# A change to a kernel

A Trainium2 kernel in raw Bass. Each change is traced through the code before it is run; then its result is given, and at the end why.

## The inputs

From the reference program:

~~~python
D_MODEL = 1024
BATCH = 1
SEQ = 512
DEPTH = 1
D_CONV = D_MODEL
CONV_WIDTH = 3
MLA_HEADS = 8
QK_NOPE = 128
QK_ROPE = 64
V_HEAD = 128
Q_LORA = 256
KV_LORA = 128
ROPE_THETA = 10000.0
Q_BLOCK = 128
MEM_LEN = 256
MEM_HEADS = 4
MEM_HEAD_DIM = D_MODEL // MEM_HEADS
N_EXPERTS = 16
EXPERT_FF = 1024
CAPACITY_FACTOR = 2
EPS = 1e-6
IN_COLS = 3 * D_CONV + Q_LORA + KV_LORA + QK_ROPE + 2 * D_MODEL
CHUNK = 64
N_META = 16
POOL_WIDTH = 512
POOL_GROUPS = 4
POOL_GROUP_DIM = POOL_WIDTH // POOL_GROUPS
POOL_WINDOWS = (2, 4, 8, 16)
GLA_HEADS = 4
GLA_DK = 64
GLA_DV = 128
GLA_KEY = GLA_HEADS * GLA_DK
GLA_VAL = GLA_HEADS * GLA_DV
GLA_GATE_RANK = 16
GLA_TAU = 16.0
D_FF = 4 * D_MODEL
IN_SIZES = (POOL_WIDTH, GLA_KEY, GLA_KEY, GLA_VAL, GLA_VAL, GLA_GATE_RANK, D_MODEL, D_MODEL)
N_IN = sum(IN_SIZES)
IN_SPLITS = [int(s) for s in np.cumsum(IN_SIZES)[:-1]]
_drawn_inputs = setup_inputs
def setup_inputs(seed=0):
    out = dict(first_inputs(seed))
    for name, value in second_inputs(seed + 1).items():
        if name != "x":
            out[name + "_2"] = value
    return out
def setup_inputs(seed=0):
    import zlib
    import numpy as np
    out = dict(_drawn_inputs(seed))
    spreads = {}
    factors = {'conv_b': 3.412,
     'q_norm_g': 8.0,
     'kv_norm_g': 8.0,
     'b_gate': 6.712,
     'norm_mem_g': 8.0,
     'norm_memkv_g': 8.0,
     'norm_moe_g': 3.392,
     'b_gate_2': 4.665,
     'gla_norm_2': 4.116}
    for name, (base, spread) in spreads.items():
        noise = np.random.default_rng([zlib.crc32(name.encode()), seed]).standard_normal(out[name].shape)
        drawn = base * np.exp(spread * noise) if base else spread * noise
        out[name] = __import__('jax').numpy.asarray(drawn.astype(out[name].dtype))
    for name, factor in factors.items():
        out[name] = (out[name] * factor).astype(out[name].dtype)
    return out
~~~

## The kernel

This version passes the check below. Parts that the changes do not touch are left out, as marked.

~~~python
from contextlib import ExitStack
import concourse.bass as bass
from concourse import mybir
import numpy as np
F32 = mybir.dt.float32
F32R = mybir.dt.float32r
I32 = mybir.dt.int32
ALU = mybir.AluOpType
ACT = mybir.ActivationFunctionType
AX_X = mybir.AxisListType.X
P = 128
D = 1024
KT = D // P
S = 512
TT = S // P
EPS = 1e-6
UC = 256
# ... lines 18 to 21 left out
QKH = NOPE + ROPE
PAIRS = HEADS // 2
# ... lines 24 to 29 stand in the diff
META = 16
CHUNK = 64
LK = 64
# ... lines 33 to 40 left out
_at = 0
for _name, _n in VEC_SIZES:
# ... lines 43 to 51 left out
U0 = {}
_at = 0
for _name, _n in STREAM:
    U0[_name] = _at
    _at += _n
MIXED = [("mix", 0), ("mix", 1), ("mk", 0), ("mix", 2), ("mk", 1), ("mix", 3), ("mk", 2), ("mk", 3),
# ... lines 58 to 64 stand in the diff
HALVES = (10, 11, 12, 13, 92, 93, 94, 95)
def cuts(g):
# ... lines 67 to 75 left out
X_BASE = {"mem": 0, "moe": KT, "fin1": KT + KT * EPAIRS}
X_BASE["mix2"] = X_BASE["fin1"] + KT
# ... lines 78 to 84 stand in the diff
for _name in (["v0", "v1", "vm0", "v2", "v3", "vm1"]
              + [f"a{i}" for i in range(8)] + [f"r{i}" for i in range(4)]
              + [f"ga{i}" for i in range(8)] + [f"gb{i}" for i in range(8)]):
    Z[_name] = len(Z) + 1
OGN = {_name: _i + 1 for _i, _name in enumerate(
# ... lines 90 to 104 left out
        self.sem, self.count, self.at = sem, 0, {}
        self.tile, self.banks = None, {}
    def mark(self, ins, label):
        ins.then_inc(self.sem, 1)
        self.banks[label] = self.tile
        self.count += 1
        self.at[label] = self.count
def build(nc, t, out):
    with ExitStack() as ctx:
# ... lines 114 to 116 left out
        def place(name, shape, dtype, offset):
            return nc.alloc_sbuf_tensor_at(name, shape, dtype, offset=offset)
        at = [base]
        def fixed(name, shape, dtype=F32):
# ... lines 121 to 127 left out
        w_hi01 = fixed("w_hi01", [P, 2, 8 * UC], F32R)
        w_lo01 = fixed("w_lo01", [P, 2, 8 * UC], F32R)
        X = fixed("X", [P, KT, S])
        ident = fixed("ident", [P, P])
        ones = fixed("ones", [P, P])
# ... lines 133 to 135 left out
        sq = fixed("sq", [P, 4, S])
# ... lines 137 to 153 left out
        R = at[0]
        assert R + 124 * 1024 <= base + size, (R, base + size)
        K = 1024
# ... lines 157 to 176 left out
        qr_hi = place("qr_hi", [P, S], F32R, base + 8 * K)
        qr_lo = place("qr_lo", [P, S], F32R, base + 10 * K)
        kr_hi = place("kr_hi", [P, S], F32R, base + 12 * K)
        kr_lo = place("kr_lo", [P, S], F32R, base + 14 * K)
# ... lines 181 to 192 left out
        kr = place("kr", [P, S], F32, R + 102 * K)
# ... lines 194 to 196 left out
        MM_hi = place("MM_hi", [P, KT, MEM], F32R, R + 48 * K)
        MM_lo = place("MM_lo", [P, KT, MEM], F32R, R + 56 * K)
        mk_hi = place("mk_hi", [P, KT, MEM], F32R, R + 64 * K)
        mk_lo = place("mk_lo", [P, KT, MEM], F32R, R + 96 * K)
        mv_hi = place("mv_hi", [P, 2, D], F32R, R + 72 * K)
# ... lines 202 to 207 stand in the diff
        ew_a = place("ew_a", [P, 2, 8 * UC], F32, R + 80 * K)
        ew_e = place("ew_e", [P, 2, 8 * UC], F32, R + 108 * K)
        ew_b = place("ew_b", [P, 4, 8 * UC], F32, ew_at)
        ew_c = place("ew_c", [P, 4, 8 * UC], F32, R)
        ew_d = place("ew_d", [P, 2, 8 * UC], F32, R + 64 * K)
# ... lines 213 to 222 left out
        HF = place("HF", [P, KT, S], F32, R + 64 * K)
        XG = place("XG", [P, KT, P], F32, R + 96 * K)
        AT = place("AT", [P, KT, P], F32, R + 100 * K)
# ... lines 226 to 232 stand in the diff
        m8 = place("m8", [EXPERTS, 8], F32, R + 107 * K + 288)
# ... lines 234 to 248 left out
        def second(name, shape, dtype=F32):
# ... lines 250 to 258 left out
        v2 = second("v2", [P, TT, 512])
        aa_at = b2[0]
        AA = second("AA", [P, 4, TOK])
# ... lines 262 to 282 left out
        ST = [place("ST0", [P, 8, P], F32, t_at), place("ST1", [P, 8, P], F32, std_at)]
# ... lines 284 to 292 left out
        bank = [ctx.enter_context(nc.psum_tensor(f"bank{i}", [P, S], F32)) for i in range(8)]
        def sem(name):
            return ctx.enter_context(nc.semaphore(name))
# ... lines 296 to 308 left out
        sq_ready = sem("sq_ready")
        acc_ready = sem("acc_ready")
        std_ready = sem("std_ready")
        hn_ready = sem("hn_ready")
# ... lines 313 to 327 left out
        lat_ready = sem("lat_ready")
# ... lines 329 to 334 left out
        qrr_ready = sem("qrr_ready")
# ... lines 336 to 345 left out
        m_hi_ready = sem("m_hi_ready")
# ... lines 347 to 352 stand in the diff
        mem_lo_ready = sem("mem_lo_ready")
# ... lines 354 to 361 left out
        mpt_1 = sem("mpt_1")
# ... lines 363 to 368 stand in the diff
        aff_ready = sem("aff_ready")
# ... lines 370 to 408 left out
        st_ready = sem("st_ready")
        og_sq_ready = sem("og_sq_ready")
        og_std_ready = sem("og_std_ready")
        og_n_ready = sem("og_n_ready")
# ... lines 413 to 429 left out
        marks = Marks(pe_done)
        def memsq(k):
            return sq[:, k // 2, (k % 2) * MEM:(k % 2 + 1) * MEM]
# ... lines 433 to 465 left out
        w_tail = [[place("w4_hi", [P, 8 * UC], F32R, ew_at), place("w4_lo", [P, 8 * UC], F32R, ew_at + 16 * K)],
                  [place("w5_hi", [P, 8 * UC], F32R, base), place("w5_lo", [P, 8 * UC], F32R, base + 8 * K)],
                  [w_hi01[:, 1, :], w_lo01[:, 1, :]],
                  [place("w7_hi", [P, 8 * UC], F32R, R + 32 * K), place("w7_lo", [P, 8 * UC], F32R, R + 40 * K)]]
        def ff_slot(g, u, hi):
            if g == NFF - 1:
                x = w_tail[u][0 if hi else 1]
                return x if u == 2 else x[:, :]
# ... lines 474 to 481 stand in the diff
                return (raw, ew_f, ew_a, ew_e)[s][:, a:b, :]
# ... lines 483 to 507 left out
        def _(pe):
# ... lines 509 to 511 left out
            def tile(free):
                b = n_tile[0] % NB
                n_tile[0] += 1
                if pending[b] is not None:
                    pe.wait_ge(*pending[b])
                pending[b] = free
                marks.tile = bank[b]
                return bank[b]
# ... lines 520 to 528 left out
            def unit(u, kt=8):
                pe.wait_ge(w_lo_ready, u + 1)
                return [dense(w_slot(u, h), kt) for h in (True, False)]
            def dense_tiles(u, name, m0, n, rhs, free, kt=8, ready=None, first=0, count=2):
# ... lines 533 to 541 left out
                marks.at[("unit", u)] = marks.at[(name, m0 + count - 1)]
            def norm_sums(name, o=bank[4]):
# ... lines 544 to 554 stand in the diff
            pe.wait_ge(consts_in, 16 * N_CONST)
            pe.wait_ge(meta_act_ready, 1)
            for k in range(KT):
                ins = pe.matmul(bank[5][:, 0:META], ones[:, :], meta_sq[:, k, :], start=(k == 0), stop=(k == KT - 1))
# ... lines 559 to 588 left out
            def project_q(t, banks):
                pe.wait_ge(stage_in, 80 * t + 80)
                pe.wait_ge(lat_ready, 5 + t + 1)
# ... lines 592 to 616 left out
            for i in range(4):
                if i == 3:
                    pe.wait_ge(lat_ready, 4)
# ... lines 620 to 623 left out
                    for j in range(2):
                        if j == 1:
# ... lines 626 to 630 left out
                            pe.wait_ge(qrr_ready, 1)
# ... lines 632 to 695 left out
            for t in range(PAIRS):
                more = t + 1 < PAIRS
                pe.wait_ge(qk_lo_ready, 4 * t + 4)
                pe.wait_ge(qrr_ready, t + 1)
# ... lines 700 to 740 left out
                dense_tiles(U0["glog"] + i, "glog", 2 * i, S, H, lambda m: (gate_ready, m + 1))
# ... lines 742 to 751 stand in the diff
                for j in range(2):
                    o = tile((mkv_ready, 8 + 2 * i + j + 1))
                    for k in range(KT):
                        ins = mm3(o[:, 0:UC], [x[:, k, j * P:(j + 1) * P] for x in M],
# ... lines 756 to 763 left out
                    dense_tiles(u, "mk", 2 * i, MEM, M, lambda m: (mkv_ready, m + 1), ready=(mem_lo_ready, 0))
# ... lines 765 to 807 left out
            mem_turn(2)
# ... lines 809 to 821 stand in the diff
                for j in range(TT // per):
# ... lines 823 to 828 left out
            def token_sums(j):
                for tt in range(TT):
                    ins = pe.matmul(bank[4][:, tt:tt + 1], sq[:, j, tt * P:(tt + 1) * P], ones[:, 0:1],
                                    start=(j == 0 and tt == 0), stop=(j == 1 and tt == TT - 1))
                return ins
# ... lines 834 to 841 stand in the diff
                o = tile((x_ready, 8 + 6 + i + 1))
                for k in range(KT):
# ... lines 844 to 862 stand in the diff
            token_major(6, 2, 6)
# ... lines 864 to 1056 left out
            for half in range(2):
# ... lines 1058 to 1063 left out
                if half == 0:
                    pe.wait_ge(x_ready, x0 + 5)
                    pe.wait_ge(acc_ready, ACC_AT["mix2"] + 6)
# ... lines 1067 to 1113 left out
            pe.wait_ge(std_ready, NORMS.index("fin1") + 1)
# ... lines 1115 to 1119 left out
            def level(l):
# ... lines 1121 to 1123 left out
                for j in range(4):
# ... lines 1125 to 1128 left out
                    for i in range(4):
                        cp, hp = 2 * (j // 2) + i // 2, i % 2
# ... lines 1131 to 1158 left out
            def update(c):
                o = tile((st_ready, 4 * (c + 1) + 4))
                r = slice(0, META) if c < 0 else slice((c % 2) * CHUNK, (c % 2 + 1) * CHUNK)
                for hp in range(2):
                    kk = KDM[r, hp * P:(hp + 1) * P] if c < 0 else KDT[r, c // 2, hp * P:(hp + 1) * P]
                    vv = VMT[r, hp * 256:(hp + 1) * 256] if c < 0 else v2[r, c // 2, hp * 256:(hp + 1) * 256]
# ... lines 1165 to 1181 stand in the diff
                for h in hs:
                    pe.wait_ge(og_sq_ready, h + 1)
# ... lines 1184 to 1188 left out
            def head_roots(hs):
                for h in hs:
                    pe.wait_ge(og_n_ready, OGN[f"r{h}"])
                    if h == 3:
                        pe.wait_ge(og_n_ready, OGN["n0"])
# ... lines 1194 to 1281 left out
            def unit_one(g, u):
# ... lines 1283 to 1291 left out
                if s == 1:
                    pe.wait_ge(std_ready, NORMS.index("ffn") + 1)
# ... lines 1294 to 1329 left out
            def final_sums(half):
                pe.wait_ge(std_ready, n + half)
                for j in range(2):
                    if j:
                        pe.wait_ge(sq_ready, 8 * n + KT * half + KT)
                    else:
                        pe.wait_ge(acc_ready, ACC_AT["fin2"] + 6 * half + 6)
# ... lines 1337 to 1368 left out
        def done(eng, label):
            eng.wait_ge(pe_done, marks.at[label])
            return marks.banks.get(label)
        @block.scalar
        def _(act):
            def split_hi(u):
                act.wait_ge(raw_in[u % RAW], 16 * (u // RAW + 1))
# ... lines 1376 to 1382 stand in the diff
                for m in ms:
                    if m >= 4:
                        act.wait_ge(acc_ready, ACC_AT[name] + m - 3)
# ... lines 1386 to 1389 left out
                    act.activation(sq_of(name)[:, (m - 1) % 3 + 1 if m else 0, :], X[:, m, :], ACT.Square).then_inc(sq_ready, 1)
# ... lines 1391 to 1393 left out
            def his(name, ms=range(KT), dst=H_hi):
                n = HN_NORMS.index(name)
                for m in ms:
                    act.wait_ge(hn_ready, 8 * n + m + 1)
# ... lines 1398 to 1424 left out
            for m, src in enumerate([cqn[:, 0, :], cqn[:, 1, :], ckvn[:, :]]):
                act.activation(sq[:, m, :], src, ACT.Square).then_inc(lat_sq_ready, 1)
# ... lines 1427 to 1477 left out
            for t in range(PAIRS):
                more = t + 1 < PAIRS
# ... lines 1480 to 1517 left out
            for k in range(KT):
                act.activation(memsq(k), memx[:, k, :], ACT.Square).then_inc(mem_sq_ready, 1)
# ... lines 1520 to 1531 left out
            for n, (kind, i) in enumerate(MIXED):
                u = U0["mixed"] + n
                if kind == "mix":
                    split_hi(u + 2)
                    if i == 2:
                        squares("mem", range(6))
# ... lines 1538 to 1543 stand in the diff
                        dst = mk_hi[:, 2 * i + j, :]
# ... lines 1545 to 1552 stand in the diff
                if (kind, i) in MEM_NORM_AT:
                    his("mem", MEM_NORM_AT[(kind, i)])
# ... lines 1555 to 1668 left out
            for m in range(KT):
                act.wait_ge(x_ready, X_BASE["fin1"] + m + 1)
                act.activation(U_hi[:, m, META:TOK], X[:, m, :], ACT.Copy, scale=g12[:, m:m + 1]).then_inc(u_hi_ready, 1)
                act.activation(sqw[:, m, :], X[:, m, :], ACT.Square, scale=wq[:, m:m + 1]).then_inc(sq_ready, 1)
# ... lines 1673 to 1679 left out
            def normalised(ms):
                for m in ms:
                    act.wait_ge(hn_ready, 24 + m + 1)
# ... lines 1683 to 1690 left out
            def z_copy(label, name, dst, cols=None, rows=P, func=ACT.Copy, view=None, **kw):
                o = done(act, label)
                src = o[0:rows, 0:cols or S]
                if view:
                    src = src.rearrange("p (a b) -> p a b", a=view)
                act.activation(dst, src, func, **kw).then_inc(z_copied, 1)
# ... lines 1697 to 1743 left out
            act.activation(de[:, :, :], B2[:, :, META + CHUNK - 1:TOK:CHUNK], ACT.Exp).then_inc(qe_exp, 1)
# ... lines 1745 to 1757 left out
            def head_his(hs):
                for h in hs:
                    act.wait_ge(og_n_ready, OGN[f"n{h}"])
# ... lines 1761 to 1793 left out
            for i in range(4):
# ... lines 1795 to 1800 left out
                for j, m in enumerate((2 * i + 1, 2 * i)):
                    act.wait_ge(hn_ready, n + j + 1)
                    act.activation(C_hi[:, m, :], T[:, m % 2, :], ACT.Copy).then_inc(h_hi_ready, 1)
                act.wait_ge(hn_ready, n + 3)
# ... lines 1805 to 1857 left out
            for half in range(2):
                c = token_half(half)
                for m in range(KT):
                    if m >= 4:
                        act.wait_ge(acc_ready, ACC_AT["fin2"] + 6 * half + m - 3)
                    act.wait_ge(x_ready, X_BASE["fin2"] + KT * half + m + 1)
                    act.activation(sq[:, (m - 1) % 3 + 1 if m else 0, c], X[:, m, c], ACT.Square).then_inc(sq_ready, 1)
# ... lines 1865 to 1868 left out
        def _(dve):
            steps = [0]
            def link(ins):
                steps[0] += 1
                ins.then_inc(dve_step, 1)
                dve.wait_ge(dve_step, steps[0])
            def rest(dst, src, hi_part):
                return dve.tensor_tensor(out=dst, in0=src, in1=hi_part.bitcast(F32), op=ALU.subtract)
# ... lines 1877 to 1885 stand in the diff
                    s = sq_of(name)
                    dve.tensor_tensor(out=s[:, 0, :], in0=s[:, 0, :], in1=s[:, (m - 1) % 3 + 1, :],
                                      op=ALU.add).then_inc(acc_ready, 1)
# ... lines 1889 to 1907 left out
            dve.memset(ones[:, :], 1.0).then_inc(ones_set, 1)
# ... lines 1909 to 1947 left out
            for i in range(4):
                u = U0["conv"] + 3 * i
                split_lo(u + 2)
                if i == 0:
                    dve.wait_ge(lat_std_ready, 1)
                    link(dve.reciprocal(rstd[:, :], std[:, :]))
                    for k in range(2):
                        dve.scalar_tensor_tensor(out=cqn[:, k, :], in0=cqn[:, k, :], scalar=vec("q_norm_g", k),
                                                 in1=rstd[:, :], op0=ALU.mult, op1=ALU.mult).then_inc(lat_ready, 1)
                for m in (2 * i, 2 * i + 1):
# ... lines 1958 to 1968 left out
                    dve.scalar_tensor_tensor(out=y, in0=v[:, 2:S + 2], scalar=vec("conv_w", 16 + m), in1=y,
                                             op0=ALU.mult, op1=ALU.add).then_inc(conv_y_ready, 1)
# ... lines 1971 to 1980 left out
                split_lo(u + 4)
                if i == 0:
                    dve.wait_ge(lat_std_ready, 2)
# ... lines 1984 to 2001 stand in the diff
                dve.wait_ge(stage_in, 80 * t + 80)
                link(dve.tensor_copy(uq_hi[:, :, :], uq_w[:, :, :]))
                rest(uq_lo[:, :, :], uq_w[:, :, :], uq_hi[:, :, :]).then_inc(lat_ready, 1)
# ... lines 2005 to 2008 left out
            def keys(t, h):
# ... lines 2010 to 2016 stand in the diff
                    rotated(0)
# ... lines 2018 to 2049 left out
            for t in range(PAIRS):
                more = t + 1 < PAIRS
# ... lines 2052 to 2062 left out
                normal(t, 3)
                attended(t, 0)
# ... lines 2065 to 2075 stand in the diff
                    keys(t + 1, 1)
                gated(2 * t)
                gated(2 * t + 1)
# ... lines 2079 to 2085 stand in the diff
                    link(dve.tensor_tensor(out=G2[:, m, :], in0=o[:, :], in1=G2[:, m, :], op=ALU.mult))
                    dve.tensor_tensor(out=G1[:, m, :], in0=G1[:, m, :], in1=G2[:, m, :], op=ALU.add)\
# ... lines 2088 to 2094 left out
            for k in range(KT):
                dve.scalar_tensor_tensor(out=memx[:, k, :], in0=memx[:, k, :], scalar=vec("norm_memkv_g", k),
                                         in1=rstd[:, 0:MEM], op0=ALU.mult, op1=ALU.mult).then_inc(mem_n_ready, 1)
            for k in range(KT):
                dve.wait_ge(mem_hi_ready, k + 1)
                rest(MM_lo[:, k, :], memx[:, k, :], MM_hi[:, k, :]).then_inc(mem_lo_ready, 1)
# ... lines 2101 to 2110 stand in the diff
                        accumulate("mem", range(5, KT - 1))
                        dve.wait_ge(x_ready, KT)
                    continue
                split_lo(u + 2)
                for j in range(2):
                    dve.wait_ge(mkv_hi_ready, 2 * MKV[(kind, i)] + j + 1)
                    if kind == "mk":
                        o, lo, hi = marks.banks[("mk", 2 * i + j)], mk_lo[:, 2 * i + j, :], mk_hi[:, 2 * i + j, :]
                    else:
                        c = slice(i * UC, (i + 1) * UC)
                        o, lo, hi = marks.banks[("mv", i, j)], mv_lo[:, j, c], mv_hi[:, j, c]
                    rest(lo, o[:, 0:UC], hi).then_inc(mkv_ready, 1)
# ... lines 2123 to 2165 left out
            for i in range(4):
                for m in (2 * i, 2 * i + 1):
                    if m == 6:
                        for n in range(4):
                            dve.wait_ge(chunk_hi_ready, n + 1)
# ... lines 2171 to 2176 stand in the diff
                    dve.tensor_scalar(HF[:, m, :], X[:, m, :], vec("norm_moe_g", m), None, ALU.mult).then_inc(hn_ready, 1)
                    if 2 <= m < 7:
                        accumulate("moe", (m - 1,))
# ... lines 2180 to 2182 left out
            dve.wait_ge(std_ready, NORMS.index("moe") + 1)
# ... lines 2184 to 2193 left out
            link(dve.reciprocal(ri[:, 0:TT], sm[:, 0:TT]))
# ... lines 2195 to 2201 stand in the diff
               .then_inc(affr_ready, 1)
            left = done(dve, "aff_t")[0:EXPERTS, :]
# ... lines 2204 to 2233 left out
            def residual(p):
                for m in range(KT):
                    o = done(dve, ("scatter", p, m))
                    dve.tensor_tensor(out=X[:, m, :], in0=o[:, :], in1=X[:, m, :], op=ALU.add).then_inc(x_ready, 1)
# ... lines 2238 to 2245 left out
            for p in range(EPAIRS):
# ... lines 2247 to 2259 left out
                else:
# ... lines 2261 to 2263 left out
                    dve.tensor_scalar(wq, wq, EPS, 1.0 / D, ALU.add, ALU.mult).then_inc(wq_ready, 1)
# ... lines 2265 to 2271 left out
            def weighted(m):
                dve.wait_ge(sq_ready, 8 * NORMS.index("mix2") + m + 1)
                if m >= 4:
                    dve.wait_ge(acc_ready, ACC_AT["mix2"] + m - 3)
                dve.tensor_tensor(out=sqw[:, m % 2, :], in0=sqw[:, m % 2, :], in1=sqw[:, m, :], op=ALU.add).then_inc(acc_ready, 1)
# ... lines 2277 to 2281 left out
            for m in range(KT):
                o = done(dve, ("scatter", EPAIRS - 1, m))
                dve.tensor_tensor(out=X[:, m, :], in0=o[:, :], in1=X[:, m, :], op=ALU.add).then_inc(x_ready, 1)
# ... lines 2285 to 2294 left out
            dve.wait_ge(std_ready, NORMS.index("mix2") + 1)
# ... lines 2296 to 2310 left out
            def normalised(m):
                if m >= 3:
                    dve.wait_ge(h_lo_ready, 16 + m - 2)
                dve.scalar_tensor_tensor(out=HN[:, m % 3, :], in0=X[:, m, :], scalar=g12[:, m:m + 1],
                                         in1=s_tok[:, META:TOK], op0=ALU.mult, op1=ALU.mult).then_inc(hn_ready, 1)
# ... lines 2316 to 2335 left out
            for i in range(2):
                o = done(dve, ("z", i))
                dve.tensor_scalar(ZB[:, i, META:TOK], o[:, :], vec("b_gate_2", i), None, ALU.add).then_inc(zb_ready, 1)
# ... lines 2339 to 2361 left out
            for c in range(2):
                dve.wait_ge(z_copied, Z[f"a{4 * c + 3}"])
                for g in (2 * c, 2 * c + 1):
                    src, n = AA[:, g, :], 1
                    if g:
                        dve.wait_ge(pool_ready, g)
                    for j in range(g + 1):
# ... lines 2369 to 2371 left out
                        src, n = dst, 2 * n
# ... lines 2373 to 2378 left out
                norm_tile("fin1", "norm_final_g", m, X[:, m, :], x_ready)
# ... lines 2380 to 2540 left out
            for i in range(4):
# ... lines 2542 to 2558 left out
                dve.tensor_tensor(out=TR_sums[:, 2, i, :], in0=T[:, 1, 0:HS], in1=TR_sums[:, 0, i, :], op=ALU.subtract)\
                   .then_inc(hn_ready, 1)
# ... lines 2561 to 2606 left out
            def second_out(g, m):
# ... lines 2608 to 2610 left out
                dve.tensor_tensor(out=X[:, m, :], in0=ffo[:, m % 2, :], in1=X[:, m, :], op=ALU.add).then_inc(x_ready, 1)
# ... lines 2612 to 2641 left out
            def final_squares(half, ms):
                c = token_half(half)
                for m in ms:
                    dve.wait_ge(sq_ready, 8 * NORMS.index("fin2") + KT * half + m + 1)
                    if m > 1:
                        dve.wait_ge(acc_ready, ACC_AT["fin2"] + 6 * half + m - 1)
                    dve.tensor_tensor(out=sq[:, 0, c], in0=sq[:, 0, c], in1=sq[:, (m - 1) % 3 + 1, c],
                                      op=ALU.add).then_inc(acc_ready, 1)
            def final_rstd(half):
                dve.wait_ge(std_ready, NORMS.index("fin2") + half + 1)
# ... lines 2652 to 2682 left out
        def _(sp):
            for dst, src in ((vecs, t["vecs"]), (meta, t["meta"])):
                sp.dma_start(full(dst), src).then_inc(consts_in, 16)
            def columns(w, c, n=UC, kt=KT):
                return w.rearrange("o (k p) n -> p (o k) n", p=P)[:, :, c:c + n]
            def load(u, src, kt=KT):
                if U0["zk"] <= u < U0["zk"] + RAW:
                    done(sp, ("mu", EPAIRS - 1, 1, 3))
                elif u >= RAW:
                    sp.wait_ge(w_lo_ready, u - RAW + 1)
                sp.dma_start(dense(raw[:, u % RAW, :], kt), src).then_inc(raw_in[u % RAW], 16)
# ... lines 2694 to 2706 left out
            sp.dma_start(slot[:, :, 192:256], columns(w_in, c + 384, 64)).then_inc(kr_dup_in, 16)
            sp.dma_start(slot[:, :, 0:192], columns(w_in, c + 256, 192)).then_inc(raw_in[u % RAW], 16)
            for dst, src in ((ident, t["ident"]), (cos_t, t["cos"]), (sin_t, t["sin"])):
                sp.dma_start(full(dst), src).then_inc(rope_in, 16)
            def stage(it):
                b = 2 * (NOPE + VH)
                src = t["w_uq"].rearrange("o (k p) (a h c) -> p (o k) a h c", p=P, h=2, c=QKH)
                for c0, c1, d0 in ((0, NOPE, 0), (NOPE, QKH, 2 * NOPE)):
                    for k in range(2):
                        sp.dma_start(uq_w[:, k, d0:d0 + 2 * (c1 - c0)].rearrange("p (h c) -> p h c", h=2),
                                     src[:, k, it, :, c0:c1]).then_inc(stage_in, 16)
# ... lines 2718 to 2737 left out
            done(sp, ("pv", PAIRS - 1, 1))
            sp.wait_ge(o_lo_ready, 2 * PAIRS)
            sp.dma_start(memx[:, :, :], t["memT"].rearrange("(k p) s -> p k s", p=P)).then_inc(mem_in, 16)
# ... lines 2741 to 2746 stand in the diff
                load(U0["mixed"] + n, columns(w, c0 + i * UC))
            matrix("memq", t["w_mem_q"], 4)
# ... lines 2749 to 2751 left out
            def expert_load(g, a, b):
                p, w, q, e = g // EUNITS, g % EUNITS // 4, g % 4 // 2, g % 2
                dst = expert_slot(g, a, b).rearrange("p q n -> p (q n)")
                src = experts[w][2 * p + e, q][:, a * 8 * UC:b * 8 * UC]
# ... lines 2756 to 2758 left out
                sp.dma_start(dst, src).then_inc(ew_in[LANDED[(g, a)][0]], 16)
# ... lines 2760 to 2764 left out
            sp.wait_ge(w_lo_ready, U0["zk"])
# ... lines 2766 to 2786 left out
            sp.wait_ge(x_ready, X_BASE["fin1"] + KT)
            for dst, src in ((reset, t["reset"]), (gate_up, t["w_gate_up_2"].rearrange("o k n -> (o k) n"))):
                sp.dma_start(full(dst), src).then_inc(b2_in, 16)
            done(sp, "sw")
            sp.dma_start(full(lmask), t["lmask"]).then_inc(lmask_in, 16)
# ... lines 2792 to 2794 left out
            sp.dma_start(full(pmix), t["w_pool_mix_2"].rearrange("o g c e -> c (o g) e")).then_inc(lmask_in, 16)
# ... lines 2796 to 2806 left out
            for j, (kind, g, i) in enumerate(SEQ):
                u = U0["ffn"] + j
                if j < RAW:
                    sp.wait_ge(w_lo_ready, u - RAW + 1)
                else:
                    sp.wait_ge(w_lo_ready, W_AT[j - RAW] + (1 if SEQ[j - RAW][0] == "one" else 2))
# ... lines 2813 to 2815 left out
            for half in range(2):
                c = token_half(half)
                for m in range(KT):
                    sp.wait_ge(out_ready, KT * half + m + 1)
                    sp.dma_start(out_v[:, m, c], X[:, m, c]).then_inc(stored, 16)
            sp.wait_ge(stored, 2 * 16 * KT)
def constants():
    c = {"ident": np.eye(P, dtype=np.float32)}
# ... lines 2824 to 2829 stand in the diff
    c["sin"][np.arange(P) % ROPE >= half] *= -1.0
    reset = np.ones(TOK, np.float32)
    reset[0] = 0.0
    reset[META::CHUNK] = 0.0
# ... lines 2834 to 2843 left out
_WEIGHTS = ["w_in", "w_conv_out", "w_uq", "w_ukv", "w_mla_out", "w_mix_out", "w_mem_q", "w_mem_kv", "w_mem_out",
            "w_exp_gate", "w_exp_up", "w_exp_down", "w_in_2", "w_pool_mix_2", "w_pool_out_2", "w_gate_up_2",
            "w_gla_out_2", "w_out_2", "w_ff1_2", "w_ff2_2"]
def kernel(**inputs):
# ... lines 2848 to 2851 left out
    x = {k: _np.asarray(v) for k, v in inputs.items()}
    arrays = {n: _np.ascontiguousarray(x[n]) for n in _WEIGHTS}
    arrays["xT"] = _np.ascontiguousarray(x["x"][0].T)
# ... lines 2855 to 2861 stand in the diff
    arrays["vecs"] = _np.ascontiguousarray(_np.concatenate(cols, axis=1))
    arrays.update(constants())
# ... lines 2864 to 2872 left out
~~~

## The check

Each version is built for the chip and then run in the instruction-level simulator with its race detector on. The run must end, and the outputs must be finite and agree with the reference within bounds. A version can fail by a data race, a semaphore race, a deadlock, NaN or inf, wrong values, a read of memory that it has not written, or a refusal by the build. The simulator fills memory that was never written with NaN and refuses most reads of bytes that still belong to an earlier tile.

## Change 1, to the kernel above

~~~diff
--- before.py
+++ after.py
@@ -24,6 +24,7 @@
 MEM = 256
 MHEADS = 4
 EXPERTS = 16
+RCOLS = 32
 CAP = 2 * S // EXPERTS
 EPAIRS = EXPERTS // 2
 CONV_COLS = 3 * D
@@ -58,7 +59,7 @@
          ("mv", 0), ("mv", 1), ("mv", 2), ("mv", 3)]
 MKV = {(_kind, _i): _i + (4 if _kind == "mv" else 0) for _kind, _i in MIXED if _kind != "mix"}
 EUNITS = 12
-MEM_NORM_AT = {("mk", 3): (0, 1), ("mv", 0): (2,), ("mv", 1): (3, 4), ("mv", 2): (5,), ("mv", 3): (6, 7)}
+MEM_NORM_AT = {("mk", 3): (0, 1), ("mv", 0): (2, 3), ("mv", 1): (4,), ("mv", 2): (5, 6), ("mv", 3): (7,)}
 BUSY = 48
 ESLOTS = 10
 SCRATCH = 32
@@ -78,7 +79,12 @@
 X_BASE["ffn"] = X_BASE["mix2"] + KT
 X_BASE["fin2"] = X_BASE["ffn"] + KT * NFF
 NORMS = ["mix1", "mem", "moe", "mix2", "fin1", "ffn", "fin2"]
-ACC_AT = {n: 6 * i for i, n in enumerate(NORMS)}
+WHOLE = ("mem", "fin1")
+ACC_AT = {}
+_at = 0
+for _name in NORMS:
+    ACC_AT[_name] = _at
+    _at += 7 if _name in WHOLE else 6
 SPLIT_NORMS = ["mix1", "mem", "mix2", "ffn"]
 HN_NORMS = ["mix1", "mem", "moe", "mix2", "ffn"]
 Z = {}
@@ -202,6 +208,8 @@
         mv_lo = place("mv_lo", [P, 2, D], F32R, R + 108 * K)
         mq_hi = place("mq_hi", [P, KT, S], F32R, R + 32 * K)
         mq_lo = place("mq_lo", [P, KT, S], F32R, R + 80 * K)
+        w3_hi = place("w3_hi", [P, 8 * UC], F32R, R + 80 * K)
+        w3_lo = place("w3_lo", [P, 8 * UC], F32R, R + 88 * K)
         mp = place("mp", [P, 2, TT, MEM], F32, R + 48 * K)
         mpt_hi = place("mpt_hi", [P, 2, 2, S], F32R, R + 56 * K)
         mpt_lo = place("mpt_lo", [P, 2, 2, S], F32R, R + 116 * K)
@@ -226,7 +234,9 @@
         aff_t = place("aff_t", [EXPERTS, S], F32, R + 100 * K)
         picked = place("picked", [P, TT, EXPERTS], F32, R + 102 * K)
         OH = place("OH", [P, TT, P], F32R, R + 104 * K)
-        w_router = place("w_router", [P, KT, EXPERTS], F32, R + 106 * K)
+        w_router = place("w_router", [P, KT, RCOLS], F32, R + 104 * K)
+        stacked = place("stacked", [P, EXPERTS], F32, R + 105 * K)
+        LG = place("LG", [P, S], F32, R + 102 * K)
         slot_ids = place("slot_ids", [P, CAP], F32, R + 106 * K + 512)
         aff = place("aff", [P, TT, EXPERTS], F32, R + 106 * K + 768)
         pos = place("pos", [P, TT, EXPERTS + 2], F32, R + 107 * K)
@@ -347,6 +357,7 @@
         m_lo_ready = sem("m_lo_ready")
         mem_in = sem("mem_in")
         mem_sq_ready = sem("mem_sq_ready")
+        mem_acc_ready = sem("mem_acc_ready")
         mem_std_ready = sem("mem_std_ready")
         mem_n_ready = sem("mem_n_ready")
         mem_hi_ready = sem("mem_hi_ready")
@@ -363,6 +374,7 @@
         mo_hi_ready = sem("mo_hi_ready")
         mo_lo_ready = sem("mo_lo_ready")
         router_in = sem("router_in")
+        lg_ready = sem("lg_ready")
         tk_ready = sem("tk_ready")
         logit_ready = sem("logit_ready")
         logit_exp = sem("logit_exp")
@@ -474,8 +486,16 @@
             return (w_hi01 if hi else w_lo01)[:, 1, :]
         def token_half(half):
             return slice(half * (S // 2), (half + 1) * (S // 2))
+        def w_third(u):
+            return 0 <= u - U0["mixed"] < len(MIXED)
+        def w_last(u):
+            if w_third(u):
+                return u - 3
+            n = U0["mixed"] + len(MIXED)
+            return u - 3 if n <= u < n + 2 else u - 2
         def w_slot(u, hi):
-            return (w_hi01 if hi else w_lo01)[:, u % 2, :]
+            i = (u - U0["mixed"]) % 3 if w_third(u) else u % 2
+            return (w3_hi if hi else w3_lo)[:, :] if i == 2 else (w_hi01 if hi else w_lo01)[:, i, :]
         def expert_slot(g, a, b):
             s = g % ESLOTS
             if s < 4:
@@ -544,11 +564,15 @@
                 n = NORMS.index(name)
                 if n:
                     pe.wait_ge(std_ready, n)
-                pe.wait_ge(acc_ready, ACC_AT[NORMS[n]] + 6)
                 s = sq_of(name)
-                pe.matmul(o[:, :], ones[:, :], s[:, 0, :], start=True, stop=False)
-                pe.wait_ge(sq_ready, 8 * n + KT)
-                mark(pe.matmul(o[:, :], ones[:, :], s[:, 1, :], start=False, stop=True), ("ss", n, KT - 1))
+                if name in WHOLE:
+                    pe.wait_ge(acc_ready, ACC_AT[name] + 7)
+                    mark(pe.matmul(o[:, :], ones[:, :], s[:, 0, :], start=True, stop=True), ("ss", n, KT - 1))
+                else:
+                    pe.wait_ge(acc_ready, ACC_AT[name] + 6)
+                    pe.matmul(o[:, :], ones[:, :], s[:, 0, :], start=True, stop=False)
+                    pe.wait_ge(sq_ready, 8 * n + KT)
+                    mark(pe.matmul(o[:, :], ones[:, :], s[:, 1, :], start=False, stop=True), ("ss", n, KT - 1))
                 marks.banks[("ss", n, KT - 1)] = o
             H = [H_hi, H_lo]
             pe.wait_ge(ones_set, 1)
@@ -742,10 +766,8 @@
             for i in range(4):
                 dense_tiles(U0["mla_out"] + i, "mla_out", 2 * i, S, [C_hi, C_lo], lambda m: (m_ready, m + 1))
                 if i == 1:
-                    for k in range(KT):
-                        pe.wait_ge(mem_sq_ready, k + 1)
-                        ins = pe.matmul(bank[5][:, 0:MEM], ones[:, :], memsq(k), start=(k == 0), stop=(k == KT - 1))
-                    mark(ins, "mem_ss")
+                    pe.wait_ge(mem_acc_ready, 3)
+                    mark(pe.matmul(bank[5][:, 0:MEM], ones[:, :], memsq(0), start=True, stop=True), "mem_ss")
             M = [MM_hi, MM_lo]
             def values_unit(u, i):
                 w = unit(u)
@@ -809,13 +831,24 @@
             mem_turn(3)
             mem_values(2)
             mem_values(3)
-            pe.wait_ge(router_in, 48)
-            def logits(ks):
+            pe.wait_ge(router_in, 64)
+            def part_logits(ks):
+                pe.wait_ge(hn_ready, 16 + ks[-1] + 1)
                 for k in ks:
-                    pe.wait_ge(hn_ready, 16 + k + 1)
-                    for tt in range(TT):
-                        ins = pe.matmul(bank[5][:, tt * EXPERTS:(tt + 1) * EXPERTS], HF[:, k, tt * P:(tt + 1) * P],
-                                        w_router[:, k, :], start=(k == 0 and tt == 0), stop=(k == KT - 1 and tt == TT - 1))
+                    r = slice(RCOLS * (k % 4), RCOLS * (k % 4 + 1))
+                    ins = pe.matmul(bank[6][r, :], w_router[:, k, :], HF[:, k, :], start=(k < 4), stop=(k >= 3))
+                return ins
+            def summed_logits():
+                pe.wait_ge(lg_ready, 1)
+                for tt in range(TT):
+                    pe.matmul(bank[5][:, tt * EXPERTS:(tt + 1) * EXPERTS], LG[:, tt * P:(tt + 1) * P], stacked[:, :],
+                              start=(tt == 0), stop=False)
+            def last_logits():
+                k = KT - 1
+                pe.wait_ge(hn_ready, 16 + k + 1)
+                for tt in range(TT):
+                    ins = pe.matmul(bank[5][:, tt * EXPERTS:(tt + 1) * EXPERTS], HF[:, k, tt * P:(tt + 1) * P],
+                                    w_router[:, k, 0:EXPERTS], start=False, stop=(tt == TT - 1))
                 return ins
             def token_major(k0, n, at):
                 per = 4 // n
@@ -834,8 +867,7 @@
             for i in range(3):
                 dense_tiles(U0["mem_out"] + i, "mem_out", 2 * i, S, H, lambda m: (x_ready, 8 + m + 1),
                             ready=(mo_lo_ready, 0))
-                if i:
-                    logits((2 * i - 2, 2 * i - 1))
+            part_logits(range(4))
             token_major(0, 4, 0)
             w = unit(U0["mem_out"] + 3)
             for i in range(2):
@@ -844,19 +876,20 @@
                     ins = mm3(o[:, :], [x[:, k, i * P:(i + 1) * P] for x in w], [x[:, k, :] for x in H], k == 0, k == KT - 1)
                 mark(ins, ("mem_out", 6 + i))
                 if i == 0:
-                    logits((4, 5))
                     token_major(4, 2, 4)
-                    logits((6,))
+                    marks.tile = bank[6]
+                    mark(part_logits(range(4, KT - 1)), "part_logits")
                     pe.wait_ge(std_ready, n)
-                    pe.wait_ge(acc_ready, ACC_AT[NORMS[n]] + 6)
+                    pe.wait_ge(acc_ready, ACC_AT["moe"] + 6)
                     token_sums(0)
             marks.at[("unit", U0["mem_out"] + 3)] = marks.at[("mem_out", 7)]
             def idle(o, n):
                 for _ in range(n):
                     pe.matmul(o[:, 0:P], ident[:, :], ident[:, :], start=True, stop=True)
             idle(bank[7], 6)
+            summed_logits()
             marks.tile = bank[5]
-            mark(logits((7,)), "logits")
+            mark(last_logits(), "logits")
             pe.wait_ge(sq_ready, 8 * n + KT)
             marks.tile = bank[4]
             mark(token_sums(1), ("ss", n, KT - 1))
@@ -1165,17 +1198,21 @@
                     ins = pe.matmul(o[:, hp * 256:(hp + 1) * 256], kk, vv, start=True, stop=True)
                 mark(ins, ("u", c))
             def heads(hs):
+                o = {}
                 for h in hs:
-                    r = slice((h % 2) * LK, (h % 2 + 1) * LK)
-                    o = tile((og_n_ready, OGN[f"s{h}"]))
+                    o[h] = tile((og_n_ready, OGN[f"s{h}"]))
                     for cp in range(TT):
-                        pe.matmul(o[:, cp * P:(cp + 1) * P], v2[:, cp, h * P:(h + 1) * P],
+                        pe.matmul(o[h][:, cp * P:(cp + 1) * P], v2[:, cp, h * P:(h + 1) * P],
                                   S2[:, h % 2, 2 * cp + h // 2, :], start=(cp == 0), stop=False)
-                    pe.wait_ge(st_ready, 32)
-                    for c in range(8):
-                        ins = pe.matmul(o[:, c * CHUNK:(c + 1) * CHUNK], ST[h // 2][r, c, :],
+                pe.wait_ge(st_ready, 32)
+                for c in range(8):
+                    for h in hs:
+                        r = slice((h % 2) * LK, (h % 2 + 1) * LK)
+                        ins = pe.matmul(o[h][:, c * CHUNK:(c + 1) * CHUNK], ST[h // 2][r, c, :],
                                         QE[r, h // 2, c * CHUNK:(c + 1) * CHUNK], start=False, stop=(c == 7))
-                    mark(ins, ("o", h))
+                        if c == 7:
+                            marks.tile = o[h]
+                            mark(ins, ("o", h))
             def head_sums(hs):
                 if hs[0]:
                     pe.wait_ge(og_std_ready, hs[0])
@@ -1376,7 +1413,7 @@
                 if U0["zk"] <= u < U0["zk"] + 2:
                     done(act, ("mu", EPAIRS - 1, 1, 3) if u == U0["zk"] else ("mu", EPAIRS - 1, 2, 0))
                 elif u - 2 >= 0:
-                    done(act, ("unit", u - 2))
+                    done(act, ("unit", w_last(u)))
                 act.activation(w_slot(u, True), raw[:, u % RAW, :], ACT.Copy).then_inc(w_hi_ready, 1)
             def squares(name, ms=range(KT)):
                 n = NORMS.index(name)
@@ -1538,6 +1575,7 @@
                     elif i == 3:
                         squares("mem", (6, 7))
                     continue
+                split_hi(u + 2)
                 for j in range(2):
                     if kind == "mk":
                         o = done(act, ("mk", 2 * i + j))
@@ -1545,8 +1583,6 @@
                     else:
                         o = done(act, ("mv", i, j))
                         dst = mv_hi[:, j, i * UC:(i + 1) * UC]
-                    if j:
-                        split_hi(u + 2)
                     act.activation(dst, o[:, 0:UC], ACT.Copy).then_inc(mkv_hi_ready, 1)
                 if (kind, i) == ("mk", 2):
                     root("mem")
@@ -1877,9 +1913,9 @@
             def split_lo(u):
                 dve.wait_ge(w_hi_ready, u + 1)
                 rest(w_slot(u, False), raw[:, u % RAW, :], w_slot(u, True)).then_inc(w_lo_ready, 1)
-            def accumulate(name, ms=range(1, KT - 1)):
+            def accumulate(name, ms=None):
                 n = NORMS.index(name)
-                for m in ms:
+                for m in ms or range(1, KT if name in WHOLE else KT - 1):
                     dve.wait_ge(sq_ready, 8 * n + m + 1)
                     if m > 1:
                         dve.wait_ge(acc_ready, ACC_AT[name] + m - 1)
@@ -1984,18 +2020,20 @@
                     link(dve.reciprocal(sq[:, 3, :], sq[:, 3, :]))
                     dve.scalar_tensor_tensor(out=ckvn[:, :], in0=ckvn[:, :], scalar=vec("kv_norm_g"), in1=sq[:, 3, :],
                                              op0=ALU.mult, op1=ALU.mult).then_inc(lat_ready, 1)
-            def rope(src, s, hi, lo):
+            def rope_parts(src):
                 half = ROPE // 2
                 for b in range(0, P, half):
                     dst = b ^ half
                     dve.tensor_tensor(out=T[dst:dst + half, 0, :], in0=src[b:b + half, :], in1=sin_t[b:b + half, :], op=ALU.mult)
                 link(dve.tensor_tensor(out=T[:, 1, :], in0=src[:, :], in1=cos_t[:, :], op=ALU.mult))
+            def rope_sum(s, hi, lo):
                 link(dve.tensor_tensor(out=T[:, 0, :], in0=T[:, 0, :], in1=T[:, 1, :], op=ALU.add))
                 link(dve.tensor_copy(hi, T[:, 0, :]))
                 rest(lo, T[:, 0, :], hi).then_inc(s, 1)
             dve.wait_ge(c_lo_ready, KT)
             dve.wait_ge(rope_in, 16 * N_ROPE)
-            rope(kr, lat_ready, kr_hi[:, :], kr_lo[:, :])
+            rope_parts(kr)
+            rope_sum(lat_ready, kr_hi[:, :], kr_lo[:, :])
             link(dve.tensor_copy(cqn_hi[:, :, :], cqn[:, :, :]))
             rest(cqn_lo[:, :, :], cqn[:, :, :], cqn_hi[:, :, :]).then_inc(lat_ready, 1)
             def query_weight(t):
@@ -2010,7 +2048,8 @@
                 dve.wait_ge(qk_hi_ready, 4 * t + 2 * h + 2)
                 rest(kn_lo[:, h, :], marks.banks[("k", t, h)][:, :], kn_hi[:, h, :]).then_inc(qk_lo_ready, 1)
             def rotated(t):
-                rope(done(dve, ("qrope", t)), qrr_ready, qr_hi[:, :], qr_lo[:, :])
+                rope_parts(done(dve, ("qrope", t)))
+                rope_sum(qrr_ready, qr_hi[:, :], qr_lo[:, :])
             for i in range(4):
                 if i == 3:
                     queries(0, 0)
@@ -2065,11 +2104,13 @@
                 turned(t, 2)
                 if t:
                     split_lo(U0["glog"] + t + 1)
+                if more:
+                    rope_parts(done(dve, ("qrope", t + 1)))
                 turned(t, 3)
                 if more:
-                    rotated(t + 1)
                     queries(t + 1, 0)
                     keys(t + 1, 0)
+                    rope_sum(qrr_ready, qr_hi[:, :], qr_lo[:, :])
                 attended(t, 1)
                 if more:
                     queries(t + 1, 1)
@@ -2079,7 +2120,15 @@
             split_lo(U0["glog"] + 5)
             for i in range(4, 8):
                 split_lo(U0["glog"] + i + 2)
+            def memory_sums():
+                dve.wait_ge(mem_sq_ready, KT)
+                link(dve.tensor_tensor(out=sq[:, 0:2, :], in0=sq[:, 0:2, :], in1=sq[:, 2:4, :], op=ALU.add))
+                dve.tensor_tensor(out=sq[:, 0, :], in0=sq[:, 0, :], in1=sq[:, 1, :], op=ALU.add).then_inc(mem_acc_ready, 2)
+                dve.wait_ge(mem_acc_ready, 2)
+                dve.tensor_tensor(out=memsq(0), in0=memsq(0), in1=memsq(1), op=ALU.add).then_inc(mem_acc_ready, 1)
             for i in range(4):
+                if i == 1:
+                    memory_sums()
                 for m in (2 * i, 2 * i + 1):
                     o = done(dve, ("mla_out", m))
                     dve.wait_ge(gate_ready, KT + m + 1)
@@ -2101,10 +2150,10 @@
             for n, (kind, i) in enumerate(MIXED):
                 u = U0["mixed"] + n
                 if kind == "mix":
+                    split_lo(u + 2)
                     for m in (2 * i, 2 * i + 1):
                         o = done(dve, ("mix_out", m))
                         dve.tensor_tensor(out=X[:, m, :], in0=o[:, :], in1=X[:, m, :], op=ALU.add).then_inc(x_ready, 1)
-                    split_lo(u + 2)
                     if i == 2:
                         accumulate("mem", range(1, 5))
                     elif i == 3:
@@ -2171,6 +2220,8 @@
                             rest(T0_lo[:, n, :], marks.banks[("tk", n)][:, :], T0_hi[:, n, :]).then_inc(chunk_lo_ready, 1)
                     if m == 7:
                         accumulate("moe", (6,))
+                        o = done(dve, "part_logits")
+                        dve.tensor_copy(LG[:, :], o[:, :]).then_inc(lg_ready, 1)
                     o = done(dve, ("mem_out", m))
                     dve.tensor_tensor(out=X[:, m, :], in0=o[:, :], in1=X[:, m, :], op=ALU.add).then_inc(x_ready, 1)
                     dve.wait_ge(x_ready, KT + m + 1)
@@ -2195,7 +2246,7 @@
             dve.tensor_tensor(out=aff[:, :, :], in0=aff[:, :, :],
                               in1=ri[:, 0:TT].unsqueeze(2).broadcast_to([P, TT, EXPERTS]), op=ALU.mult)\
                .then_inc(aff_ready, 1)
-            dve.wait_ge(router_in, 48)
+            dve.wait_ge(router_in, 64)
             dve.wait_ge(aff_ready, 1)
             link(dve.tensor_copy(affr[:, :, :, 0:2], aff[:, :, :].rearrange("p t (a b) -> p t a b", b=2)))
             dve.tensor_copy(affr[:, :, :, 2:3], rstd_t[:, :].unsqueeze(2).unsqueeze(3).broadcast_to([P, TT, EPAIRS, 1]))\
@@ -2741,6 +2792,7 @@
             sp.dma_start(w_router[:, :, :], t["w_router"]).then_inc(router_in, 16)
             sp.dma_start(slot_ids[:, :], t["slot_ids"]).then_inc(router_in, 16)
             sp.dma_start(tri[:, :], t["tri"]).then_inc(router_in, 16)
+            sp.dma_start(stacked[:, :], t["stacked"]).then_inc(router_in, 16)
             matrix("mla_out", t["w_mla_out"], 4)
             for n, (kind, i) in enumerate(MIXED):
                 w, c0 = (t["w_mix_out"], 0) if kind == "mix" else (t["w_mem_kv"], D if kind == "mv" else 0)
@@ -2824,6 +2876,7 @@
     c["slot_ids"] = np.tile(np.arange(1, CAP + 1, dtype=np.float32), (P, 1))
     half = ROPE // 2
     c["tri"] = np.triu(np.ones((P, P), np.float32))
+    c["stacked"] = np.tile(np.eye(RCOLS, dtype=np.float32)[:, 0:EXPERTS], (P // RCOLS, 1))
     inv = (1.0 / (np.float32(10000.0) ** (np.arange(0, ROPE, 2, dtype=np.float32) / np.float32(ROPE)))).astype(np.float32)
     ang = np.arange(S, dtype=np.float32)[None, :] * np.tile(inv, P // half)[:, None]
     c["cos"], c["sin"] = np.cos(ang).astype(np.float32), np.sin(ang).astype(np.float32)
@@ -2855,7 +2908,8 @@
     arrays["memT"] = _np.ascontiguousarray(x["mem"][0].T)
     arrays["meta"] = _np.ascontiguousarray(x["meta_tokens_2"].T.reshape(KT, P, META).transpose(1, 0, 2))
     arrays["keys_2"] = _np.ascontiguousarray(x["w_in_2"][0][:, 768:768 + UC].reshape(KT, P, UC).transpose(1, 0, 2))
-    arrays["w_router"] = _np.ascontiguousarray(x["w_router"][0].reshape(KT, P, EXPERTS).transpose(1, 0, 2))
+    arrays["w_router"] = _np.zeros((P, KT, RCOLS), _np.float32)
+    arrays["w_router"][:, :, 0:EXPERTS] = x["w_router"][0].reshape(KT, P, EXPERTS).transpose(1, 0, 2)
     cols = [x[n].reshape(k, P).T for n, k in VEC_SIZES]
     cols += [_np.full((P, 1), EPS, _np.float32), _np.ones((P, 1), _np.float32),
              _np.full((P, 1), EPS * EPS, _np.float32)]
~~~

### Trace

**Step 1. The diff, hunk by hunk.**
- Constants: `RCOLS = 32`; `MEM_NORM_AT` regroups the eight `his("mem", ...)` pieces (still 0..7 once each).
- `WHOLE = ("mem", "fin1")`; `ACC_AT` is now cumulative, 7 for WHOLE norms and 6 otherwise. Semaphore `acc_ready`.
- New `w3_hi`/`w3_lo` at R+80K and R+88K, 8 KiB each.
- `w_router` widened to 1024 B at R+104K; `stacked` 64 B at R+105K; `LG` 2 KiB at R+102K.
- New semaphores `mem_acc_ready` and `lg_ready`.
- `w_third`, `w_last`, `w_slot`: three weight slots for the mixed units.
- `norm_sums`: one matmul over `s[:, 0, :]` for WHOLE, after `ACC_AT[name] + 7`.
- `mem_ss`: one matmul after `mem_acc_ready` 3.
- Router: `part_logits` in bank 6 by quadrant, `summed_logits` and `last_logits` in bank 5.
- `heads`: tile allocation and matmuls interleaved over `hs`.
- ACT: `split_hi` waits on `w_last(u)`; it moves earlier for mk/mv.
- DVE: `accumulate` default range; rope in two parts; `memory_sums`; `split_lo` moved before the mix adds; `LG` copy; router wait 64.
- SP and host: `stacked` DMA and array, padded `w_router`.

**Step 2. memory_sums.** `memsq(k)` is a 256-column half of `sq[:, k // 2, :]`, so the eight squares fill sq[0:4]. The first add folds 2,3 into 0,1 and is held by `link`. The second folds 1 into 0 and adds 2 to `mem_acc_ready`; the third waits for 2, folds memsq(1) into memsq(0) and brings it to 3. The PE waits for 3. The sum over all eight k is complete, and each read-after-write on DVE has a semaphore.

**Step 3. Router arithmetic.** k=0..3 start quadrants 0..3; k=4..6 accumulate into quadrants 0..2; quadrant 3 holds k=3 alone. All 128 partitions of bank 6 are written before `LG` is copied. `stacked` is four copies of the first 16 columns of a 32-identity, so `LG.T @ stacked` sums the four partials per expert. Only tt=0 of `summed_logits` has start; that clears the bits of the bank, and the other columns overwrite, which is the Trainium skill's first idiom on its PSUM page. `last_logits` then adds k=7 to the same 64 columns. The numbers add up to all eight k.

**Step 4. Router order and space.** Four DMAs give `router_in` 64, matching both waits. `part_logits(range(4, 7))` waits for `hn_ready` 23, which DVE reaches at m=6 from mem_out 6. DVE copies `LG` at m=7 before needing mem_out 7, so no cycle arises there. `LG` (102K to 104K) lies on the tail of `mk_lo`; the copy waits for the part_logits mark, which the PE issues after the memory turns, and matmuls complete in order. `OH` (104K to 106K) covers `w_router` and `stacked`, but it is for the selection that follows the logits. Other early tenants of 104K are in lines left out.

**Step 5. Weight slots.** Assume an even U0["mixed"]. At the exit, unit end takes slot 0, last used by n=9 = end-3, and end+1 takes slot 1, last used by n=10, also u-3: correct. At the entry, unit U0 takes slot 0, last used by U0-2, while `w_last` returns U0-3. Is ACT ordered after U0-2 some other way? The calls that split units U0 and U0+1 are in lines left out, possibly behind a later `m_ready` wait. This remains an open possible race. `mq_lo` over `w3` follows memq tiles, which follow unit 11 on the PE.

**Step 6. The acc_ready count, by hand.** `ACC_AT` becomes mix1 0, mem 6, moe 13, mix2 19, fin1 25, ffn 32, fin2 38. So mem must contribute seven increments: m=1..7. Does it?

The default of `accumulate` now gives `range(1, KT)` for WHOLE names, but mem does not use the default. The mixed loop passes explicit ranges: at i == 2 `accumulate("mem", range(1, 5))`, which is m=1,2,3,4, and at i == 3 `accumulate("mem", range(5, KT - 1))`, which is m=5,6. The second line is printed and untouched by the diff. That makes 4 + 2 = 6 increments, and `acc_ready` stands at 6 + 6 = 12.

Could an unseen call add m=7? The diff adds none. In the earlier version every norm had exactly six steps (`6 * i`), so an unchanged hidden seventh mem increment would have broken that version's counts. No such line can be assumed.

**Step 7. Who waits for the seventh.** `norm_sums("mem")` would wait for `ACC_AT["mem"] + 7` = 13. The count is 12. ACT's `root("mem")`, the `his("mem", ...)` pieces and the memory query then lack their statistic. DVE's next increments are those of `accumulate("moe", ...)`, which come after mem_out results that depend on this norm. The PE therefore waits for a count that only later work could raise.

Even aside from the PE call, which is in lines left out, DVE blocks itself: moe m=1 needs no acc wait and raises 12 to 13; m=2 waits for `ACC_AT["moe"] + 1` = 14. Only DVE's own later instructions raise it. Both routes stop on every schedule.

**Step 8. Remaining places.** fin1: if its accumulate uses the default, it gives seven; its call is not printed. `heads` finishes every S2 product before the ST/QE ones, each bank keeping one start and one last stop, with `marks.tile` set per head. In the rope split, `T` is filled by `rope_parts` before `turned(t, 3)`, `queries` and `keys`, and consumed after them; the printed body of `keys` does not touch `T`, while that of `turned` is left out.

**Step 9. Weighing.** The slot entry guard of step 5 is a possible race whose closing lines are unseen. The missing m=7 accumulation is certain from printed lines: seven increments are expected by `ACC_AT` and the waits, and six are made. The forecast is that the run stops at the memory norm, with the PE waiting for `acc_ready` 13 while it stays at 12.

Verdict before the run: it deadlocks (chance of passing: 4 in 100).

### Result

The version deadlocked.

~~~text
DeadlockException: Deadlock detected!
simulate(): machine quiescent with 11 timeline(s) still parked — deadlock:
  Core 0: ACT waits for PE, PE waits for DVE, DVE waits for ACT.
  Core 0: ACT is stuck at I-10632 (Activation, kernel.py:1430): pe_done (Sem129) is 179 and must be >= 180. PE I-2880 (Matmult, kernel.py:570) would add 1, but PE is stuck at it; 622 more instructions would add to it.
  Core 0: PE is stuck at I-2880 (Matmult, kernel.py:570): acc_ready (Sem133) is 12 and must be >= 13. DVE I-13020 (TensorTensor, kernel.py:1923) would add 1, but comes 116 instructions after I-12791, where DVE is stuck; 36 more instructions would add to it.
  Core 0: DVE is stuck at I-12791 (Reciprocal, kernel.py:1928): std_ready (Sem134) is 1 and must be >= 2. ACT I-10632 (Activation, kernel.py:1430) would add 1, but ACT is stuck at it; 6 more instructions would add to it.
  Core 0: PL is stuck at I-15533 (EventSemaphore): barrier_Pool_Activation_PE_DVE_SP_gather (Sem96) is 0 and must be >= 4. ACT I-15524 (Drain, just after kernel.py:1903) would add 1, but comes 771 instructions after I-10632, where ACT is stuck; 3 more instructions would add to it.
  Core 0: SP is stuck at I-15146 (DMACopy, kernel.py:2744): w_lo_ready (Sem128) is 39 and must be >= 40. DVE I-12794 (TensorTensor, kernel.py:1912) would add 1, but 
~~~

## Trying a fix

Steps 6 and 7 found it: `acc_ready` is 12 where the PE's `norm_sums("mem")` needs 13. The repair folds the eighth square, m=7, in the explicit mixed-loop range; lowering the wait alone would drop that square. No other short explicit range for a `WHOLE` norm is printed.

~~~diff
--- before.py
+++ after.py
@@ -2158,5 +2158,5 @@
                         accumulate("mem", range(1, 5))
                     elif i == 3:
-                        accumulate("mem", range(5, KT - 1))
+                        accumulate("mem", range(5, KT))
                         dve.wait_ge(x_ready, KT)
                     continue
~~~

The patched range makes seven additions for mem, so `acc_ready` reaches 13 and moe starts from the 13 that `ACC_AT` gives it. ACT raises `sq_ready` to 16 in `squares("mem", (6, 7))`, and that needs only the fourth addition, so no new cycle arises. The risks are later parts that the deadlock hid: the router's tiles on shared bytes and the `fin1` count. They weigh less than the certain missing count. Chance of passing: 88 in 100.

The patched version passed the check.

The run confirms that the seventh `acc_ready` increment was what the memory norm lacked, and that the parts behind it, which the deadlock hid, pass the check too; the patched version was not run on a chip. The patch cures the fault: the eighth square now enters the sum that the single matmul reads. It gives up no part of the change.

## Why change 1 failed

A wait for at least a count ends only if increments that add up to that count can come before it. The rule rests on the code and the message; the Trainium skill's hang-debugging page lists an unsatisfiable set of semaphore waits as a cause of hangs. Before the change the explicit ranges were complete: they made six additions, `ACC_AT` reserved six, and a second matmul over `s[:, 1, :]` took the eighth square. A chip would likewise hang (not run).

The trace in hindsight. The forecast was right. Steps 6 and 7 decided it. One sentence of step 6 is false: not every norm of the earlier version had six additions, since `fin2` makes six for each half, twelve in all. It is the last norm, so no later count starts from it, and the six of mem stand.

Step 7 assumed the unseen call of `norm_sums("mem")`; the stuck PE matmul confirms it. DVE stops earlier than the fallback of step 7, at the Reciprocal of the memory norm.

Step 5's doubt concerns the entry to the mixed units. For an even `U0["mixed"]`, assumed because its value is not printed, units n = 0 and 1 follow users at u - 2, while `w_last` returns u - 3, one unit too early by itself. The patched version keeps that line and passed with the race detector on, so left-out lines likely order those two splits some other way. Which lines do so is not shown.

To carry over. When a change raises the count that a wait expects, list every call that makes the increments, those that pass their own range to a helper included, and recount them against the new target.
